# A change to a kernel

A Trainium2 kernel in raw Bass. Each change is traced through the code before it is run; then its result is given, and at the end why.

## The inputs

From the reference program:

~~~python
D_MODEL = 1024
BATCH = 1
SEQ = 512
DEPTH = 2
N_MIXERS = 4
D_FF = 2816
NORM_EPS = 1e-6
N_SUBLAYERS = 3
N_ADA = 3 * N_SUBLAYERS
POOL_WINDOWS = (2, 4, 8, 16)
POOL_GROUP = D_MODEL // len(POOL_WINDOWS)
POOL_MAX_W = max(POOL_WINDOWS)
FOX_HEADS = 16
FOX_HEAD_DIM = D_MODEL // FOX_HEADS
FOX_BLOCK = 128
S5_GROUP = 16
S5_GROUPS = D_MODEL // S5_GROUP
S5_STATE = 64
S5_DT_MIN = 1e-3
S5_DT_MAX = 1e-1
CONV_WIDTH = 3
LAYERS_PER_MIXER = tuple(len(range(m, DEPTH, N_MIXERS)) for m in range(N_MIXERS))
N_BRANCH = 4
BRANCH_WIDTH = 256
MLA_HEADS = 4
MLA_Q_LORA = 384
MLA_KV_LORA = 128
MLA_NOPE = 64
MLA_ROPE = 32
MLA_V = 64
FNET_GROUPS = 4
FNET_GROUP_DIM = 64
DIFF_HEADS = 4
DIFF_HEAD_DIM = 32
HGRN_HEADS = 4
HGRN_KEY_DIM = 64
HGRN_VAL_DIM = 64
HGRN_CHUNK = 64
D_FF_2 = -(-8 * D_MODEL // (3 * 256)) * 256
ROPE_THETA = 10000.0
Q_BLOCK = 128
EPS = 1e-6
IN_TOTAL = sum(IN_WIDTHS)
_drawn_inputs = setup_inputs
def setup_inputs(seed=0):
    out = dict(first_inputs(seed))
    for name, value in second_inputs(seed + 1).items():
        if name != "x":
            out[name + "_2"] = value
    return out
def setup_inputs(seed=0):
    import zlib
    import numpy as np
    out = dict(_drawn_inputs(seed))
    spreads = {}
    factors = {'norm_g': 3.896,
     'pool_scale': 3.194,
     'fox_q_gain': 8.0,
     'fox_k_gain': 8.0,
     'ln_mix_2': 3.004,
     'mla_g_qa_2': 8.0,
     'mla_g_kva_2': 8.0,
     'mla_g_qn_2': 8.0,
     'mla_g_kn_2': 8.0,
     'diff_g_qn_2': 8.0,
     'diff_g_kn_2': 8.0,
     'diff_g_sub_2': 33.15,
     'hgrn_g_on_2': 30.564,
     'ln_ffn_2': 4.047,
     'diff_lk2_2': 3.165}
    for name, (base, spread) in spreads.items():
        noise = np.random.default_rng([zlib.crc32(name.encode()), seed]).standard_normal(out[name].shape)
        drawn = base * np.exp(spread * noise) if base else spread * noise
        out[name] = jnp.asarray(drawn.astype(out[name].dtype))
    for name, factor in factors.items():
        out[name] = (out[name] * factor).astype(out[name].dtype)
    return out
~~~

## The kernel

This version passes the check below. Parts that the changes do not touch are left out, as marked.

~~~python
from contextlib import ExitStack
import numpy as np
import concourse.bass as bass
from concourse import mybir
F32 = mybir.dt.float32
F32R = mybir.dt.float32r
BF16 = mybir.dt.bfloat16
U8 = mybir.dt.uint8
ALU = mybir.AluOpType
ACT = mybir.ActivationFunctionType
AX = mybir.AxisListType
P = 128
S = 512
D = 1024
DC = D // P
# ... lines 16 to 20 left out
STAGES = 4
WORDS = 8 * P
DOWN_K = [(0, 8), (8, 8), (16, 6)]
ADA_COLS = 512
ADA_SLOTS = 8
ADA_FIRST = 2
# ... lines 27 to 29 left out
def vec_columns():
    col, at = {}, 0
    for name, n in [("c", 8), ("ada_b", 144), ("norm_g", 48), ("pool_scale", 8), ("ln_mix", 16), ("ln_ffn", 16),
# ... lines 33 to 35 left out
        col[name] = at
        at += n
# ... lines 38 to 45 stand in the diff
        self.pair = 0
        self.xchunk = 0
        self.norm = 0
        self.vec = 0
# ... lines 50 to 58 left out
        self.part = 0
# ... lines 60 to 66 left out
def build(nc, A, out):
    ctx = ExitStack()
    with ctx:
        def sem(name):
            return ctx.enter_context(nc.semaphore(name))
# ... lines 72 to 82 left out
        CH = S * 4
# ... lines 84 to 93 left out
        h_hi = at("h_hi", [P, DC * S], F32R, "h")
        h_lo = at("h_lo", [P, DC * S], F32R, "h", DC * CH)
# ... lines 96 to 105 left out
        ada_acc = at("ada_acc", [P, D], F32, "ada", 4 * ADA_COLS * 4)
        ada_first_acc = at("ada_first_acc", [P, ADA_FIRST * D], F32, "ada")
        sg = at("sg", [P, 2 * S], F32, "pairs")
        prod = at("prod", [P, 2 * S], F32, "pairs", 2 * CH)
        sq = at("sq", [P, 2 * S], F32, "pairs", 4 * CH)
        ssum = at("ssum", [P, S], F32, "stat")
        rstd = at("rstd", [P, S], F32, "stat", CH)
# ... lines 113 to 118 left out
        vec = small("vec", NVEC)
        consts = small("consts", NCONST)
# ... lines 121 to 126 stand in the diff
        sgain = small("sgain", 8)
        neglam = small("neglam", 4)
# ... lines 129 to 134 left out
        mod = small("mod", 18 * DC)
        cond = small("cond", DC)
        gain = small("gain", DC)
        coef = small("coef", DC)
# ... lines 139 to 147 stand in the diff
        w_loaded = [sem(f"w_loaded{i}") for i in range(STAGES)]
        w_hi_ready = sem("w_hi_ready")
        w_lo_ready = sem("w_lo_ready")
        unit_done = sem("unit_done")
        silu_ready = sem("silu_ready")
        prod_ready = sem("prod_ready")
        a_hi_ready = sem("a_hi_ready")
        a_ready = sem("a_ready")
        x_written = sem("x_written")
# ... lines 157 to 162 left out
        sq_ready = sem("sq_ready")
        ss_added = sem("ss_added")
        stat_ready = sem("stat_ready")
        ln_ready = sem("ln_ready")
        rstd_ready = sem("rstd_ready")
# ... lines 168 to 179 stand in the diff
        out_copied = sem("out_copied")
        out_stored = sem("out_stored")
        silu_c = sem("silu_c")
        z_ready = sem("z_ready")
# ... lines 184 to 243 left out
        def chunk(t, i, n=1):
            if isinstance(i, int):
                return t[:, i * S:(i + n) * S]
            return t[:, bass.ds(i * S, n * S)]
        def halves(t, i):
            return [t[:, i * S + a:i * S + a + S // 2] for a in (0, S // 2)]
# ... lines 250 to 271 left out
        def wk(i, m=1):
            return work[:, i * S:(i + m) * S]
# ... lines 274 to 280 left out
        FOX_Q, FOX_QH, FOX_K, FOX_KH, FOX_V, FOX_P, FOX_F, FOX_CUM = 0, 2, 4, 6, 8, 10, 18, 19
# ... lines 282 to 332 left out
        FNET_IN, FNET_SEQ, FNET_A, FNET_O = 28, 20, 10, 18
        MLA_UQ, MLA_UKV, MLA_Q, MLA_K, MLA_V, MLA_P = 14, 17, 5, 9, 18, 20
        DIFF_V, DIFF_ROPE, DIFF_O, DIFF_P = 6, 8, 10, 12
        H_Q, H_I, H_F, H_G, H_V, H_K, H_B, H_T, H_SUM, H_OUT = 0, 2, 4, 8, 10, 12, 16, 20, 26, 12
# ... lines 337 to 342 left out
        SCORES, TURNS = bank[0:3], (bank[4], bank[5])
# ... lines 344 to 397 left out
        def h_totals(i, h):
            if h == 1:
                return wk(H_F + i)
            first = H_T * S + 4 * (S - 2 * (S // h))
            return work[:, first + i * (S // h):first + (i + 1) * (S // h)]
        def h_all_totals(h):
            if h == 1:
                return wk(H_F, 4)
            first = H_T * S + 4 * (S - 2 * (S // h))
# ... lines 407 to 441 left out
        def ffn_weights(i):
            if i < 4:
# ... lines 444 to 449 stand in the diff
                return mod[:, v * DC:(v + 1) * DC]
            return zero
        ADA_IN = {0: 7, 1: 9}
        block = ctx.enter_context(nc.Block())
        @block.sync
        def _(sp):
            n = Tally()
            def load(src, rel, i=0, per=STAGES, shape=None):
                u = n.unit + rel
                if not (isinstance(i, int) and i == 0 and u < STAGES):
                    sp.wait_ge(w_hi_ready, per * i + u - STAGES + 1)
                    sp.wait_ge(w_lo_ready, per * i + u - STAGES + 1)
                k, cols = src.shape[0] // P, src.shape[1]
                slot = u % STAGES
                dst = stage[:, slot * WORDS:slot * WORDS + k * cols].rearrange("p (k c) -> p k c", k=k)
                sp.dma_start(dst, src.rearrange("(k p) c -> p k c", p=P)).then_inc(w_loaded[slot], 16)
            def ada_load(m, v, back=0):
# ... lines 467 to 471 left out
                k, half = m // 2, m % 2
# ... lines 473 to 476 left out
            def ffn(i):
# ... lines 478 to 492 left out
                count = ADA_IN.get(i, 0)
# ... lines 494 to 602 left out
        def _(act):
            n = Tally()
            def convert(rel, i=0, per=STAGES):
                u = n.unit + rel
                if isinstance(i, int) and u + per * i >= TOTAL_UNITS:
                    return
                slot = u % STAGES
                act.wait_ge(w_loaded[slot], 16 * (u // STAGES + 1) + 16 * (per // STAGES) * i)
                if not isinstance(i, int):
                    act.wait_ge(unit_done, per * i + u - 1)
                elif u + per * i >= 2 and u + per * i not in OWN_UNITS:
                    v = u + per * i
                    act.wait_ge(unit_done, v - 2 if OWN_UNITS & {v - 1, v - 2} else v - 1)
                nc.scalar.activation(weights(u, per * i)[0], stage[:, slot * WORDS:(slot + 1) * WORDS],
                                     ACT.Copy).then_inc(w_hi_ready, 1)
            def squares(d, i=0, per=0):
# ... lines 619 to 621 left out
                last = d + per * i == DC - 1
                if last:
                    nc.scalar.preload_act_table_set("natural_log_exp_and_others")
                if d + per * i >= 2:
                    act.wait_ge(ss_added, (DC - 1) * (n.xchunk // DC) + d + per * i - 1)
                if last:
                    (first, rest), (x_first, x_rest) = halves(sq, d % 2), halves(x, DC - 1)
                    act.wait_ge(x_half, n.norm + 1)
# ... lines 630 to 640 stand in the diff
                    nc.scalar.activation(r, r, ACT.Exp, scale=-0.5).then_inc((rstd_half, rstd_ready)[half], 1)
# ... lines 642 to 666 stand in the diff
                            nc.scalar.activation(chunk(sg, p % 2), GATE[p % 2][:], ACT.Silu).then_inc(silu_ready, 1)
                        else:
                            act.wait_ge(prod_ready, 2 * j + p + 1)
                            nc.scalar.activation(chunk(a_hi, 2 * j + c // 2), chunk(prod, p % 2), ACT.Copy) \
# ... lines 671 to 687 left out
            def project(kind, c, dst, rows=P, func=ACT.Copy, next_weights=True):
                rel = MIX_UNIT[kind, c]
                act.wait_ge(unit_done, n.unit + rel + 1)
                nc.scalar.activation(dst[0:rows], bank[(n.z - n.zbase) % 4][0:rows, :], func).then_inc(z_ready, 1)
                n.z += 1
                if next_weights:
                    convert(rel + 2)
# ... lines 695 to 700 left out
            def fill(f):
                rel, g = MIX_UNIT["gate", f], n.merge + f
# ... lines 703 to 925 left out
            def parts(dsts):
                for dst in dsts:
                    rows, cols = dst.shape
# ... lines 929 to 937 left out
            def recurrence(p):
# ... lines 939 to 955 left out
                for e in range(MASKED, len(LEVELS)):
# ... lines 957 to 959 left out
                    for hp in range(2):
# ... lines 961 to 963 left out
                        if h < P:
                            own = h_own(p, hp)
                            got = bank[2 * (e % 3) + hp][:].rearrange("p (b c) -> p b c", b=TB)
                            for i in range(P // h):
                                rows, cols = slice(i * h, (i + 1) * h), slice((i ^ 1) * h, ((i ^ 1) + 1) * h)
                                nc.scalar.activation(own[rows, :, cols], got[rows, :, cols], ACT.Copy) \
                                    .then_inc(hcopied, 1)
                        else:
                            for c in range(TB):
                                run = c * P // h ^ 1
                                nc.scalar.activation(h_chunk(p, hp, c)[:, run * h:(run + 1) * h], h_bank(e, hp, c),
                                                     ACT.Copy).then_inc(hcopied, 1)
# ... lines 976 to 978 left out
                nc.scalar.activation(wk(H_OUT + p), bank[4][:], ACT.Copy).then_inc(hout_copied, 1)
# ... lines 980 to 988 stand in the diff
                parts([wk(FNET_A + t) for t in range(TB)])
                project("mla", 0, wk(0))
                parts([wk(FNET_O + c) for c in range(2)])
                act.wait_ge(z_ready, n.z)
                splits([wk(FNET_O + c) for c in range(2)], 0)
                for c in range(1, 4):
                    project("mla", c, wk(c))
# ... lines 996 to 1065 left out
            nc.scalar.activation(cond[:], vec[:, VEC["c"]:VEC["c"] + DC], ACT.Silu).then_inc(silu_c, 1)
            act.wait_ge(lb_steps, 1)
            nc.scalar.activation(lbw[:, 4:12], lbw[:, 4:12], ACT.Exp).then_inc(lb_steps, 1)
            for d in range(DC):
                act.wait_ge(x_in_t, d + 1)
                if d == DC - 1:
                    (first, rest), (t_first, t_rest) = halves(x, d), halves(bank[d % 4], 0)
                    nc.scalar.activation(first, t_first, ACT.Copy).then_inc(x_half, 1)
                    nc.scalar.activation(rest, t_rest, ACT.Copy).then_inc(x_written, 1)
                else:
                    nc.scalar.activation(chunk(x, d), bank[d % 4][:], ACT.Copy).then_inc(x_written, 1)
# ... lines 1077 to 1079 left out
            convert(0)
            convert(1)
# ... lines 1082 to 1087 stand in the diff
                elif step[0] == "ffn":
                    ffn(step[1])
                elif step[0] == "pool":
                    pool_mixer()
                elif step[0] == "fox":
# ... lines 1093 to 1099 left out
        def _(dve):
            n = Tally()
            chain = [0]
            def link(ins):
                chain[0] += 1
                ins.then_inc(dve_chain, 1)
                dve.wait_ge(dve_chain, chain[0])
            def convert(rel, i=0, per=STAGES):
                u = n.unit + rel
                if isinstance(i, int) and u + per * i >= TOTAL_UNITS:
                    return
                slot = u % STAGES
                hi, lo = weights(u, per * i)
                dve.wait_ge(w_hi_ready, per * i + u + 1)
                nc.vector.tensor_tensor(lo, stage[:, slot * WORDS:(slot + 1) * WORDS], hi.bitcast(F32),
                                        ALU.subtract).then_inc(w_lo_ready, 1)
            def ada_add(m, v=0):
                u = (n.vec - ADA_FIRST) * ADA_PER_VEC + m
                k, half = m // 2, m % 2
                dve.wait_ge(ada_loaded[m % ADA_SLOTS], 16 * (u // ADA_SLOTS + 1) + v * (ADA_PER_VEC // ADA_SLOTS) * 16)
                acc = ada_acc[:, half * ADA_COLS:(half + 1) * ADA_COLS]
                w = ada_slot(m)
                if k == 0:
                    if not (isinstance(v, int) and n.vec == ADA_FIRST and v == 0):
                        dve.wait_ge(mod_summed, n.vec - ADA_FIRST + 1 + v)
                    nc.vector.tensor_scalar(acc, w, cond[:, k:k + 1], None, ALU.mult).then_inc(ada_added, 1)
                else:
# ... lines 1127 to 1139 stand in the diff
                    dve.wait_ge(mod_ready, v + 2)
                    g = VEC["norm_g"] + s * DC
                    link(nc.vector.scalar_tensor_tensor(gain[:], mod[:, (v + 1) * DC:(v + 2) * DC], 1.0,
# ... lines 1143 to 1151 stand in the diff
                            pool_low(k - 2)
                        if k == 1:
                            convert(1)
# ... lines 1155 to 1186 stand in the diff
                    .then_inc(h_ready, 1)
            def coefficients(s):
                if s < 6:
                    v = (s // 3) * 9 + (s % 3) * 3 + 2
                    dve.wait_ge(mod_ready, v + 1)
                    half = 0.5 if s % 3 != 1 else 1.0
                    link(nc.vector.tensor_scalar(coef[:], mod[:, v * DC:(v + 1) * DC], 1.0, half, ALU.add, ALU.mult))
                else:
                    link(nc.vector.memset(coef[:], 1.0))
            def residual(d, y, i=0, per=0):
                cd = coef[:, d + per * i:d + per * i + 1]
                if d + per * i == DC - 1:
# ... lines 1199 to 1207 stand in the diff
                    if ada:
                        for m in range(adds[0]):
                            ada_add(m, j)
# ... lines 1211 to 1218 stand in the diff
                                dve.wait_ge(a_ready, 2 * j + p - 1)
                            nc.vector.tensor_tensor(chunk(prod, p % 2), chunk(sg, p % 2), UP[p % 2][:], ALU.mult) \
                                .then_inc(prod_ready, 1)
# ... lines 1222 to 1224 left out
                        if c % 2:
                            dve.wait_ge(a_hi_ready, 2 * j + p + 1)
                            nc.vector.tensor_tensor(chunk(a_lo, 2 * j + c // 2), chunk(prod, p % 2),
                                                    chunk(a_hi, 2 * j + c // 2).bitcast(F32),
                                                    ALU.subtract).then_inc(a_ready, 1)
                    if ada:
                        ada_finish(j)
                count = ADA_IN.get(i, 0)
# ... lines 1233 to 1268 left out
            def next_weights(kind, c):
                convert(MIX_UNIT[kind, c] + 2)
# ... lines 1271 to 1300 left out
                        ins = nc.vector.scalar_tensor_tensor(dst[0:it["rows"]], src[0:it["rows"]],
                                                             gn[0:it["rows"]], r, ALU.mult, ALU.mult)
# ... lines 1303 to 1411 left out
            def layer_products(l):
                a = VEC["lam"] + 4 * l
                link(nc.vector.tensor_tensor(neglam[:, 0:1], vec[:, a:a + 1], vec[:, a + 1:a + 2], ALU.mult))
                nc.vector.tensor_tensor(neglam[:, 1:2], vec[:, a + 2:a + 3], vec[:, a + 3:a + 4], ALU.mult) \
                    .then_inc(lam_steps, 1)
# ... lines 1417 to 1448 left out
            def recurrence(p):
                base = n.level // len(LEVELS)
                f = H_PASS[p]
                def longer(e):
# ... lines 1453 to 1457 left out
                    for chunk_, half, back in ((H_K, 0, 0), (H_K + 2, 1, 1), (H_B, 0, 1), (H_B + 2, 1, 0)):
                        if chunk_ == H_B:
                            dve.wait_ge(hscored, 2 * (n.level + e))
                        part = hv(wk(chunk_ + p), g)[:, :, half]
# ... lines 1462 to 1481 left out
                n.level += len(LEVELS)
# ... lines 1483 to 1491 stand in the diff
                splits([wk(FNET_O + c) for c in range(2)], 0)
                latents, compressed = mla_norms(l)
                next_weights("mla", 1)
                next_weights("mla", 2)
                dve.wait_ge(z_ready, n.z + 2)
# ... lines 1497 to 1499 left out
                dve.wait_ge(z_ready, n.z + 3)
# ... lines 1501 to 1504 left out
                dve.wait_ge(z_ready, n.z)
# ... lines 1506 to 1723 left out
            first = lbw[:, 4:8].rearrange("p (a c) -> p a c", a=2)
# ... lines 1725 to 1727 left out
            nc.vector.tensor_tensor(second, logits[:, :, 1], big, ALU.subtract).then_inc(lb_steps, 1)
# ... lines 1729 to 1733 left out
            for k in range(DC):
                dve.wait_ge(ada_first_loaded[k], 16)
                if k == 0:
                    ins = nc.vector.tensor_scalar(ada_first_acc[:], ada_first[:, k], cond[:, k:k + 1], None, ALU.mult)
                else:
                    dve.wait_ge(ada_first_added, k)
                    ins = nc.vector.scalar_tensor_tensor(ada_first_acc[:], ada_first[:, k], cond[:, k:k + 1],
                                                         ada_first_acc[:], ALU.mult, ALU.add)
                ins.then_inc(ada_first_added, 1)
# ... lines 1743 to 1749 stand in the diff
            for step in STAGE_ORDER:
                if step[0] == "norm":
                    norm(step[1])
                elif step[0] == "ffn":
# ... lines 1754 to 1763 left out
                    nc.vector.tensor_copy(work[:, t * D + g * S:t * D + (g + 1) * S],
                                          bank[(2 * t + g) % 4][:]).then_inc(out_copied, 1)
# ... lines 1766 to 1772 stand in the diff
                for a, k in enumerate(ks):
                    at_ = a * cols + col
                    wh, wl = high[:, at_:at_ + P], low[:, at_:at_ + P]
# ... lines 1776 to 1781 stand in the diff
                u = n.unit
                pe.wait_ge(w_lo_ready, u + 2)
                for k in range(DC):
                    pe.wait_ge(h_ready, (n.norm - 1) * DC + k + 1)
                    for a, dst in enumerate(dsts):
                        high, low = weights(u + a, 0)
                        wh, wl = (t[:, k * cols[a]:k * cols[a] + P] for t in (high, low))
                        nc.tensor.matmul(dst, wh, chunk(h_hi, k), start=k == 0, stop=False)
                        nc.tensor.matmul(dst, wh, chunk(h_lo, k), start=False, stop=False)
# ... lines 1791 to 1822 stand in the diff
                                    pe.wait_ge(prod_ready, p - 1)
                                first_pair([GATE[p % 2][:], UP[p % 2][:]])
                            continue
                        if not (isinstance(j, int) and j == 0 and p < 2):
                            if c % 2 == 0:
                                pe.wait_ge(silu_ready, 2 * j + p - 1)
                            else:
                                pe.wait_ge(prod_ready, 2 * j + p - 1)
# ... lines 1831 to 1833 left out
                count = ADA_IN.get(i, 0)
# ... lines 1835 to 1853 left out
            def free_bank():
                at_ = n.z - n.zbase
                if n.z:
                    pe.wait_ge(z_ready, n.z - 3 if at_ >= 4 else n.zbase)
                if at_ == 3:
                    pe.wait_ge(o_ready, n.opair)
                n.z += 1
                return bank[at_ % 4]
            def project(kind, c, cols=P):
                products(free_bank()[:], MIX_UNIT[kind, c], range(DC), h_hi, h_lo, True, True, cols=cols)
# ... lines 1864 to 1898 left out
                nc.tensor.matmul(bank[4 + n.item % 2][0:rows, :], it["ones"][0:rows, 0:rows], chunk(sq, q % 2)[0:rows],
                                 start=a == 0, stop=a == len(it["srcs"]) - 1).then_inc(gsum_done, 1)
# ... lines 1901 to 2044 left out
                    nc.tensor.matmul(bank[n.rot % 4][0:r["rows"], :], r["rot"], xc, start=True, stop=True) \
# ... lines 2046 to 2055 left out
            def recurrence(p, l):
# ... lines 2057 to 2092 left out
                        if c == TB - 1:
                            ins.then_inc(hout_done, 1)
# ... lines 2095 to 2101 stand in the diff
                pe.wait_ge(mix_loaded[l], 16 * 6)
                for t in range(TB):
                    def emit(b):
                        for c in range(2):
                            ins = nc.tensor.matmul(b[:, c * 256:(c + 1) * 256], wk(FNET_IN + c)[:, t * P:(t + 1) * P],
                                                   dft, start=True, stop=True)
# ... lines 2108 to 2114 stand in the diff
                        for m in range(2 * TB):
                            sin, t = m // TB, m % TB
# ... lines 2117 to 2210 left out
            def fox():
# ... lines 2212 to 2333 left out
                for d in range(2, DC):
                    if d >= 4:
                        pe.wait_ge(x_written, n.xchunk + d - 1)
# ... lines 2337 to 2340 left out
            for d in range(DC):
                if d >= 4:
                    pe.wait_ge(x_written, d - 3)
# ... lines 2344 to 2346 left out
                ins.then_inc(x_in_t, 1)
# ... lines 2348 to 2360 stand in the diff
                elif step[0] == "ffn":
                    ffn(step[1])
                elif step[0] == "pool":
                    pool_mixer()
                elif step[0] == "fox":
# ... lines 2366 to 2369 left out
            pe.wait_ge(x_written, n.xchunk)
# ... lines 2371 to 2393 left out
MIX_UNITS = [("fnet", 0), ("fnet", 1)] + [("mla", c_) for c_ in range(5)] + [("gate", f_) for f_ in range(0, 8)] + \
    [("diff", c_) for c_ in range(6)] + [("gate", f_) for f_ in range(8, 16)] + \
    [("hgrn", c_) for c_ in H_ORDER] + [("gate", f_) for f_ in range(16, 32)] + [("out", d_) for d_ in range(DC)]
MIX_UNIT = {what_: rel_ for rel_, what_ in enumerate(MIX_UNITS)}
# ... lines 2398 to 2403 left out
for at_, step_ in enumerate(STAGE_ORDER):
# ... lines 2405 to 2410 stand in the diff
    def put(name, a):
        a = np.asarray(a)
        t[VEC[name]:VEC[name] + a.shape[0], :a.shape[1]] = a
    for name in ("c", "ada_b", "norm_g", "pool_scale"):
        put(name, np.asarray(inp[name]).reshape(-1, P))
    for name in ("ln_mix", "ln_ffn", "mla_g_qa", "mla_g_kva"):
        put(name, np.asarray(inp[name + "_2"]).reshape(-1, P))
    put("fox_q", np.tile(np.asarray(inp["fox_q_gain"]), (1, 2)))
    put("fox_k", np.tile(np.asarray(inp["fox_k_gain"]), (1, 2)))
# ... lines 2420 to 2422 left out
    put("diff_qn", np.tile(np.asarray(inp["diff_g_qn_2"]), (1, 4)))
    put("diff_kn", np.tile(np.asarray(inp["diff_g_kn_2"]), (1, 4)))
    put("diff_sub", np.tile(np.asarray(inp["diff_g_sub_2"]), (1, 2)))
    put("hgrn_on", np.tile(np.asarray(inp["hgrn_g_on_2"]), (1, 2)))
# ... lines 2427 to 2430 left out
def constants():
    c = np.zeros((P, NCONST), np.float32)
    i = np.arange(P)
    def put(name, a):
        c[:a.shape[0], CONST[name]:CONST[name] + a.shape[1]] = a
# ... lines 2436 to 2438 left out
    put("blk32", i[:, None] // 32 == i[None] // 32)
    first = (i % 32) < 16
    rot = -1.0 * ((i[:, None] == i[None] + 16) & first[None]) + ((i[:, None] == i[None] - 16) & ~first[None])
    put("rot32", rot)
    rot96 = rot.copy()
# ... lines 2444 to 2449 stand in the diff
    t = np.arange(S)
# ... lines 2451 to 2482 left out
~~~

## The check

Each version is built for the chip and then run in the instruction-level simulator with its race detector on. The run must end, and the outputs must be finite and agree with the reference within bounds. A version can fail by a data race, a semaphore race, a deadlock, NaN or inf, wrong values, a read of memory that it has not written, or a refusal by the build. The simulator fills memory that was never written with NaN and refuses most reads of bytes that still belong to an earlier tile. The race detector takes semaphore waits and drains, with what follows from them, as order. Queue order serves between TensorE's matmuls and transposes, except in the row-tile case below; on another engine it does not order a compute instruction's write after an earlier compute instruction's read, whatever the distance. It also counts as data races, when nothing orders them, two engines on one PSUM bank and 32-partition quadrant, reads included; two matmuls from different row tiles of one tiling mode into one bank and quadrant; and two Pool instructions in which different Q7 cores both read or both write the same 16 partitions, the cores being counted from each operand's start partition. A wait on an engine's compute instruction covers its earlier compute instructions. Most reads of SBUF or PSUM bytes last written under another tensor's name are refused, padding included.

## Change 1, to the kernel above

~~~diff
--- before.py
+++ after.py
@@ -38,8 +38,8 @@
     return col, at
 VEC, NVEC = vec_columns()
 CONST = {"ident": 0, "ones": P, "blk64": 2 * P, "blk32": 3 * P, "rot32": 4 * P, "rot96": 5 * P, "mask": 6 * P,
-         "dft": 7 * P}
-NCONST = 9 * P
+         "dft": 7 * P, "eye32": 9 * P}
+NCONST = 9 * P + 32
 class Tally:
     def __init__(self):
         self.unit = 0
@@ -121,6 +121,7 @@
         ident, ones, blk64, blk32, rot32, rot96, mask = (
             consts[:, CONST[c]:CONST[c] + P] for c in ("ident", "ones", "blk64", "blk32", "rot32", "rot96", "mask"))
         dft = consts[:, CONST["dft"]:CONST["dft"] + 2 * P]
+        eye32 = consts[:, CONST["eye32"]:CONST["eye32"] + 32].rearrange("p (o i) -> p o i", o=1)
         negident_r = small("negident_r", 16, F32R)
         ident_bf = small("ident_bf", P, BF16)
         mask_bf = small("mask_bf", P, BF16)
@@ -139,9 +140,11 @@
         zero = small("zero", DC)
         eps = small("eps", 1)
         gs = small("gs", S)
+        mod_own = gs
         bank = [ctx.enter_context(nc.psum_tensor(f"bank{i}", [P, S], F32)) for i in range(8)]
         GATE, UP, Y, MODS = bank[0:2], bank[2:4], bank[4:6], bank[7]
         STATS = bank[6][:, 0:S // 2], bank[2][:, 0:S // 2]
+        RAW_STATS = bank[6][:, 0:S // 2], bank[3][:, 0:S // 2]
         consts_loaded = sem("consts_loaded")
         x_loaded = sem("x_loaded")
         consts_set = sem("consts_set")
@@ -168,12 +171,18 @@
         t_ready = sem("t_ready")
         h_hi_ready = sem("h_hi_ready")
         h_ready = sem("h_ready")
+        raw_hi_ready = sem("raw_hi_ready")
+        raw_ready = sem("raw_ready")
+        raw_done = sem("raw_done")
+        raw_scaled = sem("raw_scaled")
         ada_loaded = [sem(f"ada_loaded{i}") for i in range(ADA_SLOTS)]
         ada_added = sem("ada_added")
         ada_first_loaded = [sem(f"ada_first_loaded{k}") for k in range(DC)]
         ada_first_added = sem("ada_first_added")
         mod_summed = sem("mod_summed")
         mod_ready = sem("mod_ready")
+        mod_masked = sem("mod_masked")
+        mod_picked = sem("mod_picked")
         dve_chain = sem("dve_chain")
         x_in_t = sem("x_in_t")
         out_t = sem("out_t")
@@ -444,6 +453,9 @@
                 l, s = i // 2, i % 2
                 return A["ffn_w_in"][l, s], A["ffn_w_out"][l, s]
             return A["w_gate_up_2"][i - 4], A["w_down_2"][i - 4]
+        def norm_gain(s):
+            name = ("ln_mix", "ln_ffn")[s % 2]
+            return vec[:, VEC[name] + (s - 6) // 2 * DC:VEC[name] + ((s - 6) // 2 + 1) * DC]
         def shift_of(s):
             if s < 6:
                 v = (s // 3) * 9 + (s % 3) * 3
@@ -630,11 +642,15 @@
                     nc.scalar.activation(first, x_first, ACT.Square).then_inc(sq_half, 1)
                     act.wait_ge(x_written, per * i + e + 1)
                     nc.scalar.activation(rest, x_rest, ACT.Square).then_inc(sq_ready, 1)
-                    return
-                act.wait_ge(x_written, per * i + e + 1)
-                nc.scalar.activation(chunk(sq, d % 2), chunk(x, d + per * i), ACT.Square).then_inc(sq_ready, 1)
+                else:
+                    act.wait_ge(x_written, per * i + e + 1)
+                    nc.scalar.activation(chunk(sq, d % 2), chunk(x, d + per * i), ACT.Square).then_inc(sq_ready, 1)
+                if n.norm in RAW:
+                    k = d + per * i
+                    nc.scalar.activation(chunk(h_hi, k), chunk(x, k), ACT.Copy, scale=norm_gain(n.norm)[:, k:k + 1]) \
+                        .then_inc(raw_hi_ready, 1)
             def norm():
-                for half, (r, ss) in enumerate(zip(halves(rstd, 0), STATS)):
+                for half, (r, ss) in enumerate(zip(halves(rstd, 0), RAW_STATS if n.norm in RAW else STATS)):
                     act.wait_ge((stat_half, stat_ready)[half], n.norm + 1)
                     nc.scalar.activation(r, ss, ACT.Ln, scale=1.0 / D, bias=eps[:, 0:1]).then_inc(ln_ready, 1)
                     act.wait_ge(ln_ready, 2 * n.norm + half + 1)
@@ -642,25 +658,39 @@
                 n.norm += 1
             def shifted(high, k, shift):
                 bias = shift[:, k:k + 1]
+                t = sg
+                if n.norm - 1 in RAW:
+                    t = sq
+                    if k < DC - 1:
+                        act.wait_ge(raw_done, (DC - 1) * RAW.index(n.norm - 1) + k + 1)
+                    else:
+                        act.wait_ge(unit_done, n.unit + (3 if n.norm % 2 == 0 else 2))
                 if k == 0:
-                    (first, rest), (t_first, t_rest) = halves(high, 0), halves(sg, 0)
+                    (first, rest), (t_first, t_rest) = halves(high, 0), halves(t, 0)
                     act.wait_ge(t_half, n.norm)
                     nc.scalar.activation(first, t_first, ACT.Identity, bias=bias).then_inc(h_hi_half, 1)
                     act.wait_ge(t_ready, (n.norm - 1) * DC + 1)
                     nc.scalar.activation(rest, t_rest, ACT.Identity, bias=bias).then_inc(h_hi_ready, 1)
                     return
                 act.wait_ge(t_ready, (n.norm - 1) * DC + k + 1)
-                nc.scalar.activation(high, chunk(sg, k % 2), ACT.Identity, bias=bias).then_inc(h_hi_ready, 1)
+                nc.scalar.activation(high, chunk(t, k % 2), ACT.Identity, bias=bias).then_inc(h_hi_ready, 1)
             def normed(shift):
                 for k in range(DC):
                     shifted(chunk(h_hi, k), k, shift)
+                    if n.norm - 1 in RAW and n.norm % 2 == 0 and k == 1:
+                        convert(3)
             def ffn(i):
                 def step_in(j):
                     for c in range(4):
                         p = n.pair + c // 2
                         act_u = n.unit + c
-                        convert(c + 2, j)
-                        if c % 2 == 0:
+                        raw = n.norm - 1 in RAW and isinstance(j, int) and j == 0
+                        if not raw or c >= 2:
+                            convert(c + 2, j)
+                        if c % 2 == 0 and raw:
+                            act.wait_ge(raw_scaled, RAW.index(n.norm - 1) // 2 * 2 + c // 2 + 1)
+                            nc.scalar.activation(chunk(sg, p % 2), chunk(sg, p % 2), ACT.Silu).then_inc(silu_ready, 1)
+                        elif c % 2 == 0:
                             act.wait_ge(unit_done, 4 * j + act_u + 1)
                             if not (isinstance(j, int) and j == 0 and p < 2):
                                 act.wait_ge(prod_ready, 2 * j + p - 1)
@@ -980,9 +1010,7 @@
             def mix(l):
                 n.zbase = n.z
                 n.table = "natural_log_exp_and_others"
-                convert(2)
-                project("fnet", 0, wk(FNET_IN), next_weights=False)
-                project("fnet", 1, wk(FNET_IN + 1), next_weights=False)
+                n.z += 2
                 convert(3)
                 act.wait_ge(lam_steps, 3 * l + 2)
                 nc.scalar.activation(neglam[:, 2:4], bank[7][:, 0:2], ACT.Exp).then_inc(lam_steps, 1)
@@ -1082,6 +1110,8 @@
             n.xchunk += DC
             for step in STAGE_ORDER:
                 if step[0] == "norm":
+                    if step[1] in RAW:
+                        convert(2)
                     norm()
                     if step[1] != 1:
                         normed(shift_of(step[1]))
@@ -1127,13 +1157,22 @@
                     dve.wait_ge(ada_added, v * ADA_PER_VEC + u - 1)
                     nc.vector.scalar_tensor_tensor(acc, w, cond[:, k:k + 1], acc, ALU.mult, ALU.add) \
                         .then_inc(ada_added, 1)
+            def own_sums(count, done):
+                sums = MODS[:, 0:count * 32].rearrange("p (c i) -> p c i", i=32)
+                own = mod_own[:, 0:count * 32].rearrange("p (c i) -> p c i", i=32)
+                nc.vector.tensor_tensor(own, sums, eye32.to_broadcast([P, count, 32]), ALU.mult) \
+                    .then_inc(mod_masked, 1)
+                dve.wait_ge(mod_masked, done)
+                nc.vector.tensor_reduce(mod_own[:, 0:count], own, AX.X, ALU.add).then_inc(mod_picked, 1)
+                dve.wait_ge(mod_picked, done)
             def ada_finish(v=0):
                 dve.wait_ge(mod_summed, n.vec - ADA_FIRST + v + 2)
+                own_sums(DC, n.vec - ADA_FIRST + v + 2)
                 col = (n.vec + v) * DC
                 dst = mod[:, col:col + DC] if isinstance(v, int) else mod[:, bass.ds(col, DC)]
                 b = vec[:, VEC["ada_b"] + col:VEC["ada_b"] + col + DC] if isinstance(v, int) else \
                     vec[:, bass.ds(col + VEC["ada_b"], DC)]
-                nc.vector.tensor_tensor(dst, MODS[:, 0:DC], b, ALU.add).then_inc(mod_ready, 1)
+                nc.vector.tensor_tensor(dst, mod_own[:, 0:DC], b, ALU.add).then_inc(mod_ready, 1)
             def norm(s):
                 if s < 6:
                     v = (s // 3) * 9 + (s % 3) * 3
@@ -1143,9 +1182,14 @@
                                                         vec[:, g:g + DC], ALU.add, ALU.mult))
                     g = gain
                 else:
-                    name = ("ln_mix", "ln_ffn")[s % 2]
-                    g = vec[:, VEC[name] + (s - 6) // 2 * DC:VEC[name] + ((s - 6) // 2 + 1) * DC]
+                    g = norm_gain(s)
                 shift = shift_of(s)
+                buf = sq if s in RAW else sg
+                if s in RAW:
+                    raw_low(DC - 1)
+                    if s % 2 == 0:
+                        layer_products((s - 6) // 2)
+                    convert(2)
                 def low(k):
                     if s == 1:
                         if k >= 2:
@@ -1155,32 +1199,49 @@
                         return
                     e = n.norm * DC + k
                     if k == 0:
-                        for half, (lo, t, hi) in enumerate(zip(halves(h_lo, 0), halves(sg, 0), halves(h_hi, 0))):
+                        for half, (lo, t, hi) in enumerate(zip(halves(h_lo, 0), halves(buf, 0), halves(h_hi, 0))):
                             dve.wait_ge((h_hi_half, h_hi_ready)[half], (n.norm, e)[half] + 1)
                             ins = nc.vector.scalar_tensor_tensor(lo, t, shift[:, 0:1], hi.bitcast(F32), ALU.add,
                                                                  ALU.subtract)
                         ins.then_inc(h_ready, 1)
                         return
                     dve.wait_ge(h_hi_ready, e + 1)
-                    nc.vector.scalar_tensor_tensor(chunk(h_lo, k), chunk(sg, k % 2), shift[:, k:k + 1],
+                    nc.vector.scalar_tensor_tensor(chunk(h_lo, k), chunk(buf, k % 2), shift[:, k:k + 1],
                                                    chunk(h_hi, k).bitcast(F32), ALU.add, ALU.subtract) \
                         .then_inc(h_ready, 1)
                 for k in range(DC):
                     if k >= 2:
                         dve.wait_ge(h_hi_ready if s == 1 else h_ready, n.norm * DC + k - 1)
                     if k == 0:
-                        for half, (t, xk, r) in enumerate(zip(halves(sg, 0), halves(x, 0), halves(rstd, 0))):
+                        for half, (t, xk, r) in enumerate(zip(halves(buf, 0), halves(x, 0), halves(rstd, 0))):
                             dve.wait_ge((rstd_half, rstd_ready)[half], n.norm + 1)
                             nc.vector.scalar_tensor_tensor(t, xk, g[:, 0:1], r, ALU.mult, ALU.mult) \
                                 .then_inc((t_half, t_ready)[half], 1)
                     else:
-                        nc.vector.scalar_tensor_tensor(chunk(sg, k % 2), chunk(x, k), g[:, k:k + 1], rstd[:],
+                        nc.vector.scalar_tensor_tensor(chunk(buf, k % 2), chunk(x, k), g[:, k:k + 1], rstd[:],
                                                        ALU.mult, ALU.mult).then_inc(t_ready, 1)
                     if k:
                         low(k - 1)
+                    if s in RAW and s % 2 == 0 and k in (2, 5):
+                        raw_fnet(k // 3)
+                    if s in RAW and k == 3:
+                        convert(3)
+                    if s in RAW and s % 2 and k == 5:
+                        raw_gate(0)
                 if s != 1:
                     low(DC - 1)
                 n.norm += 1
+            def raw_low(k):
+                g = norm_gain(n.norm)
+                dve.wait_ge(raw_hi_ready, DC * RAW.index(n.norm) + k + 1)
+                nc.vector.scalar_tensor_tensor(chunk(h_lo, k), chunk(x, k), g[:, k:k + 1], chunk(h_hi, k).bitcast(F32),
+                                               ALU.mult, ALU.subtract).then_inc(raw_ready, 1)
+            def raw_fnet(c):
+                dve.wait_ge(unit_done, n.unit + c + 1)
+                nc.vector.tensor_tensor(wk(FNET_IN + c), bank[c][:], rstd[:], ALU.mult).then_inc(z_ready, 1)
+            def raw_gate(p):
+                dve.wait_ge(unit_done, n.unit + 2 * p + 1)
+                nc.vector.tensor_tensor(chunk(sg, p), GATE[p][:], rstd[:], ALU.mult).then_inc(raw_scaled, 1)
             def pool_low(k):
                 dve.wait_ge(pooled_hi_ready, k + 1)
                 nc.vector.tensor_tensor(chunk(h_lo, k), bank[2 + k % 2][:], chunk(h_hi, k).bitcast(F32), ALU.subtract) \
@@ -1199,9 +1260,11 @@
                     for half, (xd, yd) in enumerate(zip(halves(x, DC - 1), (y[:, 0:S // 2], y[:, S // 2:S]))):
                         nc.vector.scalar_tensor_tensor(xd, yd, cd, xd, ALU.mult, ALU.add) \
                             .then_inc((x_half, x_written)[half], 1)
-                    return
-                nc.vector.scalar_tensor_tensor(chunk(x, d + per * i), y, cd, chunk(x, d + per * i),
-                                               ALU.mult, ALU.add).then_inc(x_written, 1)
+                else:
+                    nc.vector.scalar_tensor_tensor(chunk(x, d + per * i), y, cd, chunk(x, d + per * i),
+                                                   ALU.mult, ALU.add).then_inc(x_written, 1)
+                if n.norm in RAW and d + per * i:
+                    raw_low(d + per * i - 1)
             def ffn(i, s):
                 def step_in(j, ada):
                     adds = ADA_FIRST_ADDS if isinstance(j, int) else ADA_ADDS
@@ -1211,8 +1274,17 @@
                     for c in range(4):
                         p = n.pair + c // 2
                         u = n.unit + c
-                        convert(c + 2, j)
-                        if c % 2:
+                        raw = n.norm - 1 in RAW and isinstance(j, int) and j == 0
+                        if not raw or c >= 2:
+                            convert(c + 2, j)
+                        if raw and c == 1:
+                            dve.wait_ge(unit_done, u + 1)
+                            link(nc.vector.tensor_tensor(chunk(prod, 0), UP[0][:], rstd[:], ALU.mult))
+                            raw_gate(1)
+                            dve.wait_ge(silu_ready, p + 1)
+                            nc.vector.tensor_tensor(chunk(prod, 0), chunk(prod, 0), chunk(sg, 0), ALU.mult) \
+                                .then_inc(prod_ready, 1)
+                        elif c % 2:
                             dve.wait_ge(silu_ready, 2 * j + p + 1)
                             dve.wait_ge(unit_done, 4 * j + u + 1)
                             if not (isinstance(j, int) and j == 0 and p < 2):
@@ -1483,9 +1555,6 @@
                 fill(f + 1)
                 fill(f + 2)
             def mix(l, s):
-                layer_products(l)
-                next_weights("fnet", 0)
-                next_weights("fnet", 1)
                 layer_scalars(l)
                 next_weights("mla", 0)
                 n.z += 2 + TB + 1 + 2
@@ -1743,7 +1812,8 @@
             convert(0)
             convert(1)
             dve.wait_ge(mod_summed, 1)
-            nc.vector.tensor_tensor(mod[:, 0:ADA_FIRST * DC], MODS[:, 0:ADA_FIRST * DC],
+            own_sums(ADA_FIRST * DC, 1)
+            nc.vector.tensor_tensor(mod[:, 0:ADA_FIRST * DC], mod_own[:, 0:ADA_FIRST * DC],
                                     vec[:, VEC["ada_b"]:VEC["ada_b"] + ADA_FIRST * DC], ALU.add) \
                 .then_inc(mod_ready, ADA_FIRST)
             n.vec = ADA_FIRST
@@ -1766,7 +1836,7 @@
         @block.tensor
         def _(pe):
             n = Tally()
-            def products(dst, rel, ks, hi, lo, first, last, i=0, per=STAGES, cols=P, col=0, more=False):
+            def products(dst, rel, ks, hi, lo, first, last, i=0, per=STAGES, cols=P, col=0, more=False, done=None):
                 u = n.unit + rel
                 high, low = weights(u, per * i)
                 pe.wait_ge(w_lo_ready, per * i + u + 1)
@@ -1776,6 +1846,8 @@
                     nc.tensor.matmul(dst, wh, chunk(hi, k), start=first and a == 0, stop=False)
                     nc.tensor.matmul(dst, wh, chunk(lo, k), start=False, stop=False)
                     ins = nc.tensor.matmul(dst, wl, chunk(hi, k), start=False, stop=last and a == len(ks) - 1)
+                if done is not None:
+                    ins.then_inc(done, 1)
                 if not more:
                     ins.then_inc(unit_done, 1)
             def first_pair(dsts, cols=(P, P)):
@@ -1791,32 +1863,59 @@
                         ins = nc.tensor.matmul(dst, wl, chunk(h_hi, k), start=False, stop=k == DC - 1)
                         if k == DC - 1:
                             ins.then_inc(unit_done, 1)
+            def column_sums(acc, count):
+                for j in range(4):
+                    rows = slice(32 * j, 32 * j + 32)
+                    part = acc.rearrange("p (c q) -> p c q", q=P)[:, :, rows]
+                    ins = nc.tensor.matmul(MODS[rows, 0:count * 32], ones[:, 0:32], part, start=True, stop=True)
+                ins.then_inc(mod_summed, 1)
             def ada_sum(v=0):
                 pe.wait_ge(ada_added, (n.vec - ADA_FIRST + v + 1) * ADA_PER_VEC)
                 pe.wait_ge(mod_ready, n.vec + v)
-                for c in range(DC):
-                    ins = nc.tensor.matmul(MODS[:, c:c + 1], ada_acc[:, c * P:(c + 1) * P], ones[:, 0:1],
-                                           start=True, stop=True)
-                ins.then_inc(mod_summed, 1)
+                column_sums(ada_acc, DC)
             def busy_work(spare, count):
                 for _ in range(count):
                     nc.tensor.matmul(spare[:], ones, consts[:, 0:S], start=True, stop=True)
-            def norm():
+            def norm_sums(sums):
                 n.xchunk += DC
                 pe.wait_ge(ss_added, (DC - 1) * (n.norm + 1))
                 if n.norm:
                     pe.wait_ge(rstd_ready, n.norm)
-                for ss, most in zip(STATS, halves(ssum, 0)):
+                for ss, most in zip(sums, halves(ssum, 0)):
                     nc.tensor.matmul(ss, ones, most, start=True, stop=False)
-                for half, (ss, last) in enumerate(zip(STATS, halves(sq, (DC - 1) % 2))):
+                for half, (ss, last) in enumerate(zip(sums, halves(sq, (DC - 1) % 2))):
                     pe.wait_ge((sq_half, sq_ready)[half], (n.norm + 1, n.xchunk)[half])
                     nc.tensor.matmul(ss, ones, last, start=False, stop=True).then_inc((stat_half, stat_ready)[half], 1)
+            def norm():
+                norm_sums(STATS)
                 busy_work(bank[3], 3)
                 n.norm += 1
+            def raw_start(dsts):
+                r = RAW.index(n.norm)
+                def raw_products(rels, k):
+                    for rel in rels:
+                        products(dsts[rel], rel, (k,), h_hi, h_lo, k == 0, k == DC - 1, col=k * P, more=True,
+                                 done=unit_done if k == DC - 1 else raw_done if rel == len(dsts) - 1 else None)
+                for k in range(DC):
+                    if k == 4:
+                        norm_sums(RAW_STATS)
+                    pe.wait_ge(raw_ready, DC * r + k + 1)
+                    raw_products((0,), k)
+                for k in range(DC):
+                    raw_products(range(1, len(dsts)), k)
+                n.norm += 1
+            def first_normed(dst, rel):
+                for k in range(DC):
+                    pe.wait_ge(h_ready, (n.norm - 1) * DC + k + 1)
+                    products(dst, rel, (k,), h_hi, h_lo, k == 0, k == DC - 1, col=k * P, more=k < DC - 1)
             def ffn(i):
                 def step_in(j, ada):
                     for c in range(4):
                         p = n.pair + c // 2
+                        if isinstance(j, int) and j == 0 and n.norm - 1 in RAW:
+                            if c == 3:
+                                first_normed(UP[p % 2][:], c)
+                            continue
                         if isinstance(j, int) and j == 0 and c < 2:
                             if c == 0:
                                 if p >= 2:
@@ -2095,7 +2194,7 @@
                 n.level += len(LEVELS)
             def mix(l):
                 n.zbase = n.z
-                first_pair([free_bank()[:] for c in range(2)])
+                raw_start([free_bank()[:] for c in range(2)])
                 pe.wait_ge(lam_steps, 3 * l + 1)
                 nc.tensor.matmul(bank[7][:, 0:2], ones, neglam[:, 0:2], start=True, stop=True).then_inc(lam_steps, 1)
                 pe.wait_ge(z_ready, n.z)
@@ -2108,7 +2207,7 @@
                         return ins
                     part(emit)
                 turned_in = n.z
-                project("mla", 0)
+                first_normed(free_bank()[:], MIX_UNIT["mla", 0])
                 pe.wait_ge(z_ready, turned_in)
                 for c in range(2):
                     def emit(b):
@@ -2348,13 +2447,14 @@
             pe.wait_ge(consts_set, 1)
             def first_modulation():
                 pe.wait_ge(ada_first_added, DC)
-                for c in range(ADA_FIRST * DC):
-                    ins = nc.tensor.matmul(MODS[:, c:c + 1], ada_first_acc[:, c * P:(c + 1) * P], ones[:, 0:1],
-                                           start=True, stop=True)
-                ins.then_inc(mod_summed, 1)
+                column_sums(ada_first_acc, ADA_FIRST * DC)
             n.vec = ADA_FIRST
             for step in STAGE_ORDER:
                 if step[0] == "norm":
+                    if step[1] in RAW:
+                        if step[1] % 2:
+                            raw_start([GATE[0][:], UP[0][:], GATE[1][:]])
+                        continue
                     norm()
                     if n.norm == 1:
                         first_modulation()
@@ -2405,6 +2505,7 @@
     if step_[0] in ("fox", "mix") or step_[0] == "ffn" and step_[1] >= 2:
         OWN_UNITS.add(sum(UNITS_OF[s_[0]] for s_ in STAGE_ORDER[:at_]) + 1)
 N_NORMS = sum(s[0] == "norm" for s in STAGE_ORDER)
+RAW = (6, 7, 8, 9)
 TOTAL_UNITS = sum(UNITS_OF[s[0]] for s in STAGE_ORDER)
 def vec_table(inp):
     t = np.zeros((NVEC, P), np.float32)
@@ -2444,6 +2545,7 @@
     rot96[:64] = rot96[:, :64] = rot96[96:] = rot96[:, 96:] = 0
     put("rot96", rot96)
     put("mask", np.where(i[:, None] >= i[None], 0.0, -1e30))
+    put("eye32", i[:, None] % 32 == i[None, :32])
     f = 2 * np.pi * (i[:, None] * i[None] % 64) / 64
     scale = (i[:, None] // 64 == i[None] // 64) / np.sqrt(64.0 * S)
     put("dft", np.concatenate([np.cos(f) * scale, np.sin(f) * scale], 1))
~~~

### Trace

1. Hunks in order.
 - Constants and buffers: `eye32` adds 32 columns to `consts` (128 bytes per partition). `mod_own` is `gs` under another Python name. `RAW_STATS` takes banks 6 and 3.
 - Semaphores: `raw_hi_ready`, `raw_ready`, `raw_done`, `raw_scaled`, `mod_masked`, `mod_picked`.
 - `norm_gain(s)`: the gain columns of norms 6 to 9.
 - ACT: `squares` also writes raw `h_hi`. `norm` reads `RAW_STATS`. `shifted` reads `sq` and waits on PE. `normed` and `ffn` move `convert` calls. `mix` loses `convert(2)` and two projections. The main loop gains `convert(2)`.
 - DVE: `own_sums`, `raw_low`, `raw_fnet`, `raw_gate`. `norm` gains `convert(2)` and `convert(3)`. `mix` loses two `next_weights` and `layer_products`.
 - PE: `products(done=)`, `column_sums`, `norm_sums`, `raw_start`, `first_normed`.
 - `RAW = (6, 7, 8, 9)`, and the `eye32` table.

2. Modulation sums. `column_sums` issues four matmuls with stationary `ones[:, 0:32]` and moving `part` of [128, count, 32], into `MODS[32j:32j+32, 0:count*32]`. With count 16 that is 512 fp32 columns, exactly one bank; with count 8 it is 256. All four use K = 128, so they differ in column tile only, and each `start=True` clears its own quadrant, as the Trainium skill's PSUM page states. Row 32j+r, column 32c+i holds the sum of column 128c+32j+i. `eye32` keeps i = r, so the reduce gives the wanted [128, count]. The values are right.

3. Does `mod_own` get overwritten while still being read? The next `own_sums` follows `dve.wait_ge(mod_summed, n.vec - ADA_FIRST + v + 2)`. PE raises that count only after `pe.wait_ge(mod_ready, n.vec + v)`, and `mod_ready` comes from the last reader of `mod_own`. For v = 0 and `n.vec` = 2 the waits are `mod_summed` 2 and `mod_ready` 2, and the `mod_masked` target is 2 after the first call's 1. After seven vectors the next target is 9 - 2 + 0 + 2 = 9, and 8 are already counted. The reduce is also safe in place: output c lands at column c after columns 32c to 32c+31 were read, and later inputs lie above. This closes. The other users of `gs` are left out.

4. Raw high and low parts. `squares(d)` writes `chunk(h_hi, d)` after `act.wait_ge(x_written, per * i + e + 1)`. That residual follows PE's down or out product, so the gate and up matmuls that read the old `h_hi` are complete. `raw_low(d - 1)` inside `residual(d)` waits `raw_hi_ready` at 8r + d, supplied by `squares(d - 1)`, which needs only `x_written` for d - 1 and earlier square sums. The last chunk goes through `raw_low(DC - 1)` in `norm`. Eight increments come per norm on each side. The banks used by the out products are left out.

5. `raw_start` for norm 6, with N = `n.unit`. `dsts` are banks 0 and 1. For k = 0..7 unit 0 runs `products(..., (k,), col=k * P, more=True)`, with the sums inserted at k = 4 on banks 6 and 3. Then unit 1 runs k = 0..7. `done` is `raw_done` for k < 7 on rel 1, seven increments; at k = 7 it is `unit_done` for each rel. `unit_done` reaches N+1, then N+2. ACT's `shifted` waits `raw_done` k+1 for k < 7 and `unit_done` N+2 for k = 7, so `h_hi` is not overwritten before its raw reader. For norm 7 rel 2 is last and the final wait is N+3. Consistent.

6. `sq` as the temporary. DVE writes `halves(buf, 0)` after `rstd_half` and `rstd_ready`, which follow `stat_half` and `stat_ready`, hence PE's last read of `sq` and all `ss_added`. Later chunks k ≥ 2 wait `h_ready` at k - 1, after both readers of chunk k - 2. This closes.

7. Weight conversion, ffn (norms 7 and 9). ACT runs `convert(2)` before `norm()`, then `convert(3)` in `normed` at k == 1, since after norm 7 `n.norm` is 8 and `n.norm % 2 == 0`. DVE runs `convert(2)` before its loop and `convert(3)` at k == 3. ACT's call stands after `shifted` k = 1, which needs only `t_ready` for k = 1. Its own wait is `unit_done` N+1 (`OWN_UNITS` holds N+1 = v - 2), which PE posts at the end of unit 0. No cycle here.

8. Weight conversion, mix (norms 6 and 8). Does ACT reach `convert(3)` before DVE needs it? On DVE the guard is `if s in RAW and k == 3: convert(3)`, with no parity test, so it also runs for s = 6. It waits `dve.wait_ge(w_hi_ready, per * i + u + 1)` with u = N+3, i.e. N+4. ACT posts `w_hi_ready` once per converted unit in order; after units 0 and 1 and its `convert(2)` the count is N+3.

9. The fourth increment on ACT. In `normed` the condition is `n.norm - 1 in RAW and n.norm % 2 == 0 and k == 1`. After norm 6 `n.norm` is 7, so it is false. The next printed `convert(3)` is in `mix`, after `n.z += 2`, and `mix` is entered only after `normed(shift_of(step[1]))` has issued all eight `shifted` calls.

10. By hand for s = 6. DVE writes t for k = 0, 1, 2, 3, with `low(0)`, `low(1)` and `low(2)`; `raw_fnet(0)` at k = 2 waits `unit_done` N+1, which PE supplies. `t_ready` stands at 48 + 4 = 52. Then DVE blocks at `w_hi_ready` ≥ N+4. ACT finishes `shifted` k = 3 at `t_ready` 52, then at k = 4 waits `act.wait_ge(t_ready, (n.norm - 1) * DC + k + 1)` = 53. The 53rd increment is DVE's t for k = 4, behind the blocked wait. ACT cannot pass to `mix`, and DVE cannot pass `convert(3)`.

11. Could another increment break the cycle? Only ACT's `convert` is printed as raising `w_hi_ready`, one per unit. An earlier extra conversion would convert unit 3 twice, since `mix` still does it. DMA loading and PE progress do not raise it. In the earlier code DVE's matching `convert(3)` was `next_weights("fnet", 1)` inside `mix`, after its norm loop, so no cycle existed then.

12. Other places. `raw_fnet` supplies the two `z_ready` increments that the removed projections gave, matching ACT's `n.z += 2`. `raw_gate(0)` at k = 5 waits N+1, and `raw_gate(1)` waits N+3, both posted by `raw_start`. `layer_products` moves earlier on DVE only, raising `lam_steps`, with PE's matching wait still in `mix`.

13. Weighing. The modulation path, raw accumulation and ffn conversions close on the printed lines. The mix norm has a certain cycle on every schedule: DVE at k = 3 waits for ACT's fourth weight conversion, and ACT at k = 4 waits for DVE's next t. The forecast is that the run stops in norm 6 with ACT and DVE waiting on each other.

Verdict before the run: it deadlocks (chance of passing: 4 in 100).

### Result

The version deadlocked.

~~~text
DeadlockException: Deadlock detected!
simulate(): machine quiescent with 18 timeline(s) still parked — deadlock:
  core 0 I-1197: parked on SemWait { wait: SyncWait { sync_type: semaphore, id: 107, ant_name: Some("w_hi_ready"), wait_mode: sem_ge_imm, wait_value: Some(313), wait_reg: None }, receive_overhead_ns: 0 }
  core 0 I-16177: parked on SemWait { wait: SyncWait { sync_type: semaphore, id: 161, ant_name: Some("z_ready"), wait_mode: sem_ge_imm, wait_value: Some(27), wait_reg: None }, receive_overhead_ns: 12 }
  core 0 I-2110: parked on SemWait { wait: SyncWait { sync_type: semaphore, id: 121, ant_name: Some("sq_ready"), wait_mode: sem_ge_imm, wait_value: Some(57), wait_reg: None }, receive_overhead_ns: 8 }
  core 0 I-3772: parked on SemWait { wait: SyncWait { sync_type: semaphore, id: 126, ant_name: Some("t_ready"), wait_mode: sem_ge_imm, wait_value: Some(53), wait_reg: None }, receive_overhead_ns: 8 }
  core 0 I-8122: parked on SemWait { wait: SyncWait { sync_type: semaphore, id: 107, ant_name: Some("w_hi_ready"), wait_mode: sem_ge_imm, wait_value: Some(313), wait_reg: None }, receive_overhead_ns: 7 }
[cut]
~~~

## Trying a fix

Steps 8 to 11 found it: w_hi_ready 313 is DVE's N+4 at k == 3, t_ready 53 is ACT's wait at k = 4. The list is cut. The repair must supply ACT's fourth conversion before k = 4, once; placing it in normed keeps the early conversion.

~~~diff
--- before.py
+++ after.py
@@ -678,5 +678,5 @@
                 for k in range(DC):
                     shifted(chunk(h_hi, k), k, shift)
-                    if n.norm - 1 in RAW and n.norm % 2 == 0 and k == 1:
+                    if n.norm - 1 in RAW and k == 1:
                         convert(3)
             def ffn(i):
@@ -1012,5 +1012,4 @@
                 n.table = "natural_log_exp_and_others"
                 n.z += 2
-                convert(3)
                 act.wait_ge(lam_steps, 3 * l + 2)
                 nc.scalar.activation(neglam[:, 2:4], bank[7][:, 0:2], ACT.Exp).then_inc(lam_steps, 1)
~~~

ACT now converts unit 3 after shifted k = 1 in all four raw norms, waiting only for its load and unit_done N+1, which unit 0 of raw_start posts. DVE at k == 3 then gets N+4, and mix no longer converts it again, so the counts stay. The main risk is a second fault in mix or in norms 7 to 9, which the deadlock hid, likely over left-out bank or buffer uses. Chance of passing: 72 in 100.

The patched version passed the check.

The run confirms that no deadlock is left and that the first one hid no second fault that the check can find; the patched version was not run on a chip. It cures the cycle and gives up no part of the change. "The repair must supply ACT's fourth conversion before k = 4" is too strong: moving DVE's call behind its loop in the mix norms would break the cycle too. The risk named in left-out lines did not appear.

## Why change 1 failed

The rule comes from the code: each engine runs its own stream in order, and semaphores alone join them. A wait may therefore not stand in front of an instruction that the engine posting the awaited increment needs first. Before the change, DVE's matching call was `next_weights("fnet", 1)` in `mix`, behind its whole norm loop. The Trainium skill's hang page lists unsatisfiable semaphore waits as a cause of hangs, so a chip would hang too (not run).

The trace in hindsight. The forecast before the first run was right. Step 10 decided it, with ACT's wait at exactly the `t_ready` value printed; the printed 313 fits N+4 but does not test it, since N is in no printed line. Step 9 found the parity test that the patched version removes, and step 11 saw that an earlier conversion needs the later call gone. One detail is false: step 7 says that ACT's call after `shifted` k = 1 needs only `t_ready`, but `shifted` also waits on `raw_done` there. PE posts that from units 0 to 2 without unit 3, so step 7's conclusion stands. Step 3 left other users of `gs`, and step 4 the out products' banks, to left-out lines; the patched version changes neither, so the simulator accepted both.

To carry over. When a semaphore-ordered conversion is moved into a loop on two engines, compare the guards on both sides for each kind of caller, and check that the producer's call precedes any wait on an increment the consumer issues after its own call.
